# A change to a kernel

A Trainium2 kernel in raw Bass. Each change is traced through the code before it is run; then its result is given, and at the end why.

## The inputs

From the reference program:

~~~python
D_MODEL = 2048
BATCH = 1
SEQ = 256
DEPTH = 1
ATTN_HEAD_DIM = 64
D_ATTN = D_MODEL // 2
N_ATTN_HEADS = D_ATTN // ATTN_HEAD_DIM
ROT_DIM = ATTN_HEAD_DIM // 4
ROPE_THETA = 500000.0
DILATED_PATTERNS = ((128, 1), (512, 4), (2048, 16))
ATTN_BLOCK = 128
SSM_HEAD_DIM = 64
D_SSM = D_MODEL // 2
N_SSM_HEADS = D_SSM // SSM_HEAD_DIM
SSM_GROUPS = 4
SSM_STATE = 128
CONV_WIDTH = 4
SSD_CHUNK = 128
D_CONV = D_SSM + 2 * SSM_GROUPS * SSM_STATE
DT_MIN = 1e-3
DT_MAX = 1e-1
D_MIX = D_ATTN + D_SSM
D_IN = 3 * D_ATTN + D_SSM + D_CONV + N_SSM_HEADS
N_MEM = 256
N_CROSS_HEADS = 4
CROSS_HEAD_DIM = 128
D_CROSS = N_CROSS_HEADS * CROSS_HEAD_DIM
D_FF = 4 * D_MODEL
EPS = 1e-6
PLE_DIM = 256
RMS_EPS = 1e-6
N_HEADS = 16
QK_NOPE_DIM = 128
QK_ROPE_DIM = 64
V_HEAD_DIM = 128
QK_HEAD_DIM = QK_NOPE_DIM + QK_ROPE_DIM
Q_LORA_RANK = 768
KV_LORA_RANK = 512
ROPE_THETA_2 = 10000.0
Q_BLOCK = 128
D_RNN = D_MODEL
RNN_BLOCKS = 16
RNN_BLOCK_DIM = D_RNN // RNN_BLOCKS
LRU_C = 8.0
def setup_inputs(seed=0):
    out = dict(first_inputs(seed))
    for name, value in second_inputs(seed + 1).items():
        if name != "x":
            out[name + "_2"] = value
    return out
def setup_inputs(seed=0):
    import zlib
    import numpy as np
    out = dict(_drawn_inputs(seed))
    spreads = {}
    factors = {'g_q': 4.307,
     'g_k': 3.848,
     'g_attn_out': 3.756,
     'conv_b': 3.072,
     'g_ssm_out': 4.007,
     'g_cross': 8.0,
     'g_mem': 8.0,
     'g_cq': 8.0,
     'g_ck': 8.0,
     'g_mlp': 2.855,
     'b_gate_2': 62.296,
     'q_norm_2': 8.0,
     'kv_norm_2': 5.996,
     'conv_b_2': 41.584,
     'b_rg_a_2': 200.0,
     'b_rg_x_2': 64.0,
     'ple_norm_2': 200.0,
     'w_rg_a_2': 64.0,
     'w_rg_x_2': 7.306,
     'lru_lambda_2': 60.336,
     'ffn_norm_2': 8.0,
     'w_peer_q_2': 4.476,
     'peer_subkeys_2': 4.473,
     'peer_u_2': 4.93,
     'peer_v_2': 4.438,
     'p_2': 6.385,
     'w_ple_gate_2': 8.0,
     'w_ple_proj_2': 6.396}
    for name, (base, spread) in spreads.items():
        noise = np.random.default_rng([zlib.crc32(name.encode()), seed]).standard_normal(out[name].shape)
        drawn = base * np.exp(spread * noise) if base else spread * noise
        out[name] = jnp.asarray(drawn.astype(out[name].dtype))
    for name, factor in factors.items():
        out[name] = (out[name] * factor).astype(out[name].dtype)
    return out
~~~

## The kernel

This version passes the check below. Parts that the changes do not touch are left out, as marked.

~~~python
from contextlib import ExitStack
import numpy as np
import concourse.bass as bass
from concourse import mybir
F32 = mybir.dt.float32
U32 = mybir.dt.uint32
I32 = mybir.dt.int32
R32 = mybir.dt.float32r
ALU = mybir.AluOpType
ACT = mybir.ActivationFunctionType
AXX = mybir.AxisListType.X
NEG = -1e30
EPS = 1e-6
T = 256
UNIT = 1024
NRAW = 3
NPAIR = 5
CONSTS = [("ident", 128), ("ones", 128), ("rot2", 128), ("triu", 128), ("sel1", 7), ("mask", 384),
          ("iota", 16), ("invf", 8), ("eps", 1), ("eps128", 1), ("minus_half", 1)]
VECS = [("g_mix", 16), ("g_cross", 16), ("g_mem", 16), ("g_mlp", 16), ("attn_norm", 16), ("ffn_norm", 16),
# ... lines 21 to 25 left out
LAYERS = [("w_ck", 4, 8, 128, 2, False), ("w_cv", 4, 4, 256, 4, True), ("w_v", 8, 4, 256, 4, True),
          ("w_qk", 16, 4, 256, 4, True), ("w_dt", 1, 8, 128, 2, False), ("w_xbc", 16, 8, 128, 2, False),
          ("w_z", 8, 8, 128, 2, False), ("w_out", 16, 8, 128, 2, False), ("w_cq", 4, 8, 128, 2, False),
          ("w_co", 16, 4, 256, 1, False), ("w_up0", 32, 8, 128, 2, False), ("w_down0", 16, 8, 128, 4, False),
          ("w_up1", 32, 8, 128, 2, False), ("w_down1", 16, 8, 128, 4, False), ("w2_low", 11, 8, 128, 2, False),
          ("w2_xr", 16, 8, 128, 2, False), ("w2_yr", 16, 8, 128, 2, False), ("w2_gr", 16, 8, 128, 2, False),
          ("w2_ga", 16, 8, 128, 2, False), ("w2_rnn_o", 16, 8, 128, 2, False), ("w2_uq", 24, 6, 128, 1, False),
# ... lines 33 to 38 stand in the diff
    for name, n in items:
        out[name] = (at, n)
        at += n
    return out, at
class Layer:
# ... lines 44 to 49 stand in the diff
        self.order = [(b, p) for b in range(self.blocks) for p in range(self.parts)]
        if self.name in LATE:
            self.order[:6] = [(b, p) for p in range(2) for b in range(3)]
    def after(self, unit, j):
        return self.done0 + (unit - self.unit0) * self.per + j + 1
    def done(self, c):
        b, j = divmod(c, self.per)
        return self.after(self.unit0 + self.order.index((b, self.parts - 1)), j)
# ... lines 58 to 76 left out
SQ = counted([("mem", 2), ("ssm3", 1), ("g_mlp", 16), ("q_norm", 2), ("kv_norm", 1), ("ple_norm", 8)])
# ... lines 78 to 80 left out
NORM = counted([("mem", 1), ("g_mix", 1), ("attn", 1), ("ssm0", 1), ("ssm1", 1), ("ssm2", 1), ("ssm3", 1), ("g_cross", 1), ("g_mlp", 1), ("attn_norm", 1),
# ... lines 82 to 86 left out
RXN = {"mem": 1, "g_mix": 2, "g_cross": 3, "g_mlp": 4, "attn_norm": 5, "ffn_norm": 6, "ple_norm": 7}
NORMED = counted([(n, 16) for n in ("g_mix", "g_cross", "g_mlp", "attn_norm", "ffn_norm", "ple_norm")])
CAUSAL = ((0, 128), (128, 256))
class Engine:
    def __init__(self, e, own=None):
        self.e, self.own, self.n, self.met, self.last = e, own, 0, {}, None
    def wait_ge(self, sem, n):
        if n > self.met.get(id(sem), 0):
            self.met[id(sem)] = n
            self.e.wait_ge(sem, n)
    def prev(self):
        if self.last is not None:
            self.wait_ge(*self.last)
    def done(self, ins, sig=None):
        if sig is None:
            self.n += 1
            sig = (self.own, self.n)
        ins.then_inc(sig[0], 1)
        self.last = sig
# ... lines 106 to 108 left out
def drain(g):
    for _ in g:
        pass
# ... lines 112 to 127 left out
def build(nc, A, out):
    ctx = ExitStack()
    with ctx:
        def sb(name, shape, dt=F32):
            return ctx.enter_context(nc.sbuf_tensor(name, shape, dt))
        def sem(name):
            return ctx.enter_context(nc.semaphore(name))
        co, ncon = offsets(CONSTS)
        vo, nvec = offsets(VECS)
        L, NUNITS = stream()
        STREAM = [A[n[:5]][int(n[5:])] if n[:5] in ("w2_uk", "w2_uv") else A[n][b * a.parts + p]
                  for n, a in L.items() for b, p in a.order]
        X = sb("X", [128, 16, T])
        with nc.sbuf_tensor("HF", [128, 2, 16 * T], F32) as HF:
            pass
        HS = sb("HS", [128, 2, 16 * T], R32)
        with nc.sbuf_tensor("BIG", [128, 20480], F32) as BIG:
            pass
        BIGR = sb("BIGR", [128, 20480], R32)
# ... lines 147 to 149 left out
        HL = sb("HL", [128, NPAIR, 2, UNIT], R32)
# ... lines 151 to 156 left out
        TMP = sb("TMP", [128, 2, 1024])
# ... lines 158 to 160 left out
        KEEP = sb("KEEP", [128, 4, T])
# ... lines 162 to 164 left out
        RX, CX = KEEP[:, 2, :], KEEP[:, 3, :]
        PS = [ctx.enter_context(nc.psum_tensor(f"ps{i}", [128, 512], F32)) for i in range(8)]
        norm_bank, tr_bank, out_bank = PS[3][:, :], PS[6][:, :], PS[7][:, :]
        def bank(L, c):
            return PS[(L.chunk0 + c) % 3][:, :]
# ... lines 170 to 181 left out
        def bigr(o, n):
            return BIGR[:, o:o + n * T].rearrange("p (c t) -> p c t", t=T)
        def tmp(i):
            return TMP[:, i, :].rearrange("p (c t) -> p c t", t=T)
        hs = [HS[:, j, :].rearrange("p (c t) -> p c t", t=T) for j in range(2)]
# ... lines 187 to 192 stand in the diff
        pin = [HS[:, 0, 2048:2560].rearrange("p (c t) -> p c t", t=T),
               HS[:, 0, 2560:3072].rearrange("p (c t) -> p c t", t=T)]
        MEM = chunks(16384, 16)
        QT, QK = chunks(0, 8), chunks(0, 16)
        VT = big(4096, 2048).rearrange("p (i d) -> p i d", i=2)
# ... lines 198 to 232 left out
        Q2 = [BIGR[:, o:o + T] for o in (7680, 7936, 10496, 10752)]
        KHI, KLO = bigr(19712, 1)[:, 0, :], bigr(19968, 1)[:, 0, :]
        os_ = [bigr(0, 16), HS[:, :, :].rearrange("p a b -> p (a b)")[:, 2048:6144].rearrange("p (c t) -> p c t", t=T)]
# ... lines 236 to 269 left out
        last = [3, pair[2], pair[3], 4, 0, 1, 2, 3, pair[2], pair[3]]
        NG = len(gathers)
        def buffer(q):
            return q % 4 if q < 16 else early[(q - 16) % 10] if q < NG - 10 else last[q - NG + 10]
# ... lines 274 to 293 left out
        s_hi, s_lo, s_mm = sem("unit_high"), sem("unit_low"), sem("products_done")
        s_bank = [sem(f"bank{i}_evacuated") for i in range(3)]
# ... lines 296 to 299 left out
        s_nhi, s_nlo, s_rx = sem("normed_high"), sem("normed_low"), sem("rstd_ready")
        s_rb = sem("head_rstd_ready")
        s_v, s_a = sem("vector_op"), sem("scalar_op")
# ... lines 303 to 306 left out
        s_acs, s_acshi, s_acslo = sem("decay_sums"), sem("decay_sums_high"), sem("decay_sums_low")
        s_zs, s_conv, s_silu = sem("z_silu"), sem("conv_done"), sem("xbc_silu")
        s_seg, s_segx, s_ssw, s_sst = sem("segments"), sem("segments_exp"), sem("ssd_weights"), sem("ssd_gated")
        s_memhi, s_memlo = sem("mem_high"), sem("mem_low")
        s_half, s_mxa, s_mxs = sem("rms_scaled"), sem("attn_cut"), sem("ssm_cut")
# ... lines 312 to 317 stand in the diff
        s_yhi, s_ys = sem("y_high"), sem("y_cut")
        s_low, s_lowhi, s_lowcut = sem("low_scaled"), sem("low_high"), sem("low_cut")
        s_kr, s_qp = sem("kr_roped"), sem("qp_roped")
        s_ohi, s_mixin, s_mixhi, s_mix = (sem("o_high"), sem("mix_in"), sem("mix_high"),
                                                sem("mix_cut"))
# ... lines 323 to 340 left out
        def sig_bank(L, c):
            g = L.chunk0 + c
            return s_bank[g % 3], g // 3 + 1
# ... lines 344 to 352 left out
        def sync(e):
# ... lines 354 to 359 left out
            for u in range(NRAW, NUNITS):
# ... lines 361 to 363 left out
                if u in (4, 5):
                    for i in (2 * u - 8, 2 * u - 7):
                        e.dma_start(X[:, 4 * i:4 * i + 4, :], A["xT"][:, 4 * i:4 * i + 4, :]).then_inc(s_x[i], 16)
                if u == 6:
                    e.dma_start(POSI, A["positions"]).then_inc(s_pos, 16)
                if u == L["w2_low"].unit0 + 6:
                    e.wait_ge(s_mm, L["w_down1"].end())
# ... lines 371 to 375 left out
                if u == L["w_pq"].unit0 + 4:
                    e.wait_ge(s_mm, L["w2_out"].end())
                    e.dma_start(SK, A["subkeys"]).then_inc(s_sk, 16)
                if u == L["w2_pp"].unit0 + 4:
                    e.wait_ge(s_mm, L["w_pq"].end())
# ... lines 381 to 387 left out
        def gpsimd(e):
            g = Engine(e, s_g)
            def square_sums(name, m, n=16):
                for c in range(0, n, m):
# ... lines 392 to 394 left out
                    for j in range(m):
# ... lines 396 to 399 left out
                        else:
                            g.done(e.tensor_tensor(NSUM[:, :], NSUM[:, :], sq[:, j, :], ALU.add), sig)
            for i in range(8):
# ... lines 403 to 409 left out
                elif i < 4:
                    g.done(e.tensor_tensor(RS[:, 0, :], MEM[:, i, :], MEM[:, i, :], ALU.mult))
                    g.prev()
                    g.done(e.tensor_tensor(NSUM[:, :], NSUM[:, :], RS[:, 0, :], ALU.add))
                else:
                    g.done(e.tensor_tensor(NSUM[:, :], NSUM[:, :], tmp(1)[:, i - 4, :], ALU.add),
# ... lines 416 to 422 left out
            def chunk_sums(name, groups, m):
                for j in range(groups):
                    g.wait_ge(s_psq, PSQ[name] + j + 1)
                    for c in range(m):
                        sig = (s_padd, PSQ[name] + j + 1) if c == m - 1 else None
                        if j + c == 0:
                            continue
                        g.prev()
                        g.done(e.tensor_tensor(NSUM[:, :], tmp(0)[:, 0, :] if (j, c) == (0, 1) else NSUM[:, :], tmp(j)[:, c, :],
                                               ALU.add), sig)
# ... lines 433 to 443 left out
            for q, (table, n, k) in enumerate(gathers):
                i, h = divmod(n, 8)
                slot, count, before = place[q]
# ... lines 447 to 453 left out
                elif slot >= 4:
                    after = pair.index(slot) if slot > 4 else 4
                    e.wait_ge(s_mm, unit_end[L["w2_pp"].unit0 + (after if after < 4 else -1)])
# ... lines 457 to 461 left out
        def tensor(e):
# ... lines 463 to 467 left out
            def mm(o, l, r, start, stop):
                return e.matmul(o, l, r, start=start, stop=stop, skip_group_check=True)
# ... lines 470 to 472 left out
            def bank_done(L, c):
                pe.wait_ge(*sig_bank(L, c))
# ... lines 475 to 477 left out
            def dense(L, src, evac=None, bg=None, norm=None):
                for u in range(L.unit0, L.unit0 + L.units):
                    block, part = L.order[u - L.unit0]
                    pe.wait_ge(s_lo, u + 1)
                    wh, wl = HL[:, u % NPAIR, 0, :], HL[:, u % NPAIR, 1, :]
                    for j in range(L.per):
                        c = block * L.per + j
                        g = L.chunk0 + c
# ... lines 486 to 494 stand in the diff
                                mm(o, xh, wh[:, w], first, False)
                                mm(o, xh, wl[:, w], False, False)
                                p = mm(o, xl, wh[:, w], False, last)
                            else:
                                w = slice(k * L.cw + j * 128, k * L.cw + j * 128 + 128)
                                mm(o, wh[:, w], xh, first, False)
                                mm(o, wh[:, w], xl, False, False)
                                p = mm(o, wl[:, w], xh, False, last)
                        p.then_inc(s_mm, 1)
                        if norm is not None and u == L.unit0:
                            norm()
                        if part == L.parts - 1:
                            if evac is not None:
                                evac(c)
                            have[L.name] = c + 1
                    if L.tokens or u < L.unit0 + L.units - 1:
                        step(bg)
            def normed(name):
                def src(k):
                    pe.wait_ge(s_nlo, NORMED[name] + k + 1)
                    return hs[0][:, k, :], hs[1][:, k, :]
                return src
            def cut_by(x, sem, count):
# ... lines 518 to 523 stand in the diff
                    pe.wait_ge(s_nfree, n)
                pe.wait_ge(s_square, q + 1)
                for k in range(m):
                    p = mm(norm_bank[:, 0:T], con("ones"), sq[:, k, :], first and k == 0, last and k == m - 1)
                p.then_inc(s_sq, 1)
            def norm_end(name, groups=16):
                pe.wait_ge(s_padd, PSQ[name] + groups)
                pe.wait_ge(s_nfree, NORM[name])
                mm(norm_bank[:, 0:T], con("ones"), NSUM[:, :], True, True).then_inc(s_nsum, 1)
# ... lines 533 to 538 left out
            def mem_sum():
                pe.wait_ge(s_con, 16)
                pe.wait_ge(s_padd, PSQ["mem"] + 1)
                mm(norm_bank[:, 0:T], con("ones"), NSUM[:, :], True, False)
                for j in range(2):
                    pe.wait_ge(s_square, SQ["mem"] + j + 1)
                    for k in range(4):
                        p = mm(norm_bank[:, 0:T], con("ones"), tmp(j)[:, k, :], False, j == 1 and k == 3)
                    p.then_inc(s_sq, 1)
            def first():
# ... lines 549 to 556 left out
                columns(RX, RXN["g_mix"], TURN["rx"])
# ... lines 558 to 560 left out
            def head_rstd(nch, k, q):
                score_free(k)
                pe.wait_ge(s_hsquare, q + 1)
                for c in range(nch):
                    p = mm(score_bank(k)[0:nch, 0:T], con("sel1")[:, 3 - c:3 - c + nch], tmp(1)[:, c, :], c == 0, c == nch - 1)
# ... lines 566 to 580 left out
            def softmax_head(name, h, score, P, PT, vl, lo, rows, ahead=2):
# ... lines 582 to 596 left out
                mm(ob[:, 0:T], vl(0), PT[:, 0:T], True, False)
                mm(ob[:, 128:T], vl(1), PT[:, T:T + 128], False, True).then_inc(s_out, 1)
                yield
            def attn(h):
                c, lo = h // 2, 64 * (h % 2)
                def score(b):
                    pe.wait_ge(s_free3, TURN3["qk"] + 2 * (h // 4) + 2)
                    for i, (at, w) in enumerate(CAUSAL):
                        p = mm(b[:, at:at + w], QK[lo:lo + 64, c, i * 128:i * 128 + 128], QK[lo:lo + 64, 8 + c, 0:w],
                               True, True)
                    return p
                if h == 0:
                    bank_done(L["w_v"], 7)
                yield from softmax_head("attn", h, score, AP_[h % 4], APT,
                                        lambda kt: VT[:, kt, h * 64:h * 64 + 64], lo, 64, 3)
            def turned3(src, t):
                pe.wait_ge(s_free3, t)
                for o, x in src:
                    p = tr(o, x)
                p.then_inc(s_turn3, 1)
            def turned(src, t):
                pe.wait_ge(s_tfree, t)
                for j, s in enumerate(src):
# ... lines 620 to 642 left out
            def ssd_head(h):
# ... lines 644 to 659 left out
                mm(score_bank(k)[:, 0:T], sel, ACS_HALVES[1], False, True).then_inc(s_score, 1)
# ... lines 661 to 664 left out
                mm(tr_bank[:, 0:64], BT[:, g * 128:g * 128 + 128], XW, True, True).then_inc(s_turn, 1)
# ... lines 666 to 671 left out
                mm(ob[:, 128:T], PV, ECS[h % 3], False, True).then_inc(s_out, 1)
# ... lines 673 to 752 left out
            def mixers():
                yield from first()
# ... lines 755 to 758 left out
            mem = cut_by(memh, s_memlo, lambda k: k + 1)
# ... lines 760 to 763 left out
            for name in ("w_v", "w_qk", "w_dt", "w_xbc", "w_z"):
                dense(L[name], normed("g_mix"), None, g_bg)
# ... lines 766 to 773 left out
            def ending():
# ... lines 775 to 779 left out
                drain(g_bg)
# ... lines 781 to 784 left out
            drain(g_end)
# ... lines 786 to 788 left out
            def cross(h):
# ... lines 790 to 794 left out
                bank_done(L["w_cv"], 3)
                bank_done(L["w_cq"], h)
                for i in range(2):
                    p = mm(score_bank(k)[:, i * T:i * T + T], CQ[:, h, i * 128:i * 128 + 128], CK[:, h, :], True, True)
# ... lines 799 to 801 left out
                for i in range(2):
                    p = mm(norm_bank[:, 2 * h + i:2 * h + i + 1], tmp(0)[:, h, i * 128:i * 128 + 128], con("ones")[:, 0:1], True,
# ... lines 804 to 816 left out
                for kt in range(2):
                    p = mm(out_bank[:, 0:T], CV[:, kt, h * 128:h * 128 + 128], CPT[:, kt * T:kt * T + T], kt == 0, kt == 1)
# ... lines 819 to 821 left out
            dense(L["w_cq"], normed("g_cross"), evac_cq, g_cr, lambda: norm_end("g_cross"))
            drain(g_cr)
            def mlp_squares():
                yield
                for c in range(16):
                    ones(NORM["g_mlp"], SQ["g_mlp"] + c, sq_slot(c, 1), 1, c == 0, c == 15)
                    if c % 2:
                        yield
# ... lines 830 to 837 stand in the diff
                    while xr[0] < c0 + 4:
                        yield
                    yield
                    for c in range(c0, c0 + 4):
                        k = SCORE["rglru"] + c
# ... lines 843 to 845 left out
                        mm(score_bank(k)[:, 0:T], WRG[:, c * 128:c * 128 + 128], XR[:, c, :], True, True)
                        mm(score_bank(k)[:, T:2 * T], WRG[:, 2048 + c * 128:2048 + c * 128 + 128], XR[:, c, :], True,
# ... lines 848 to 855 left out
            dense(L["w2_xr"], normed("attn_norm"), evac_xr, g_rg)
            dense(L["w2_yr"], normed("attn_norm"), None, g_rg)
            drain(g_rg)
            dense(L["w2_gr"], normed("attn_norm"))
            dense(L["w2_ga"], normed("attn_norm"))
            def rope2(k, buf):
                score_free(k)
                mm(score_bank(k)[:, 0:T], con("rot2"), buf, True, True).then_inc(s_score, 1)
            def low_norms():
                yield from rms_steps("q_norm", 0, [4, 2], 0, 6)
                yield from rms_steps("kv_norm", 0, [4], 0, 4)
                bank_done(L["w2_low"], 10)
                rope2(SCORE["kr"], KR[:, 0, :])
            g_low = low_norms()
            dense(L["w2_rnn_o"], cut_by(ys, s_ys, lambda k: k // 4 + 1), None, g_low)
            drain(g_low)
            dense(L["w2_uq"], cut_by(cqs, s_lowcut, lambda k: (k + 1) // 2 + 1))
            low = cut_by(cks, s_lowcut, lambda k: (k + 1) // 2 + 5)
            def mla(h):
                def score(b):
                    pe.wait_ge(s_qp, h // 2 + 1)
                    pe.wait_ge(s_kr, 1)
                    bank_done(L["w2_uq"], h)
                    bank_done(L[f"w2_uk{h // 2}"], h % 2)
                    for i, (at, w) in enumerate(CAUSAL):
                        mm(b[:, at:at + w], QN[:, h, i * 128:i * 128 + 128], K2[:, h, 0:w], True, False)
                        mm(b[:, at:at + w], Q2[h % 4][:, i * 128:i * 128 + 128], KHI[:, 0:w], False, False)
                        p = mm(b[:, at:at + w], Q2[h % 4][:, i * 128:i * 128 + 128], KLO[:, 0:w], False, True)
                    return p
                def value(kt):
                    bank_done(L[f"w2_uv{h // 2}"], kt)
# ... lines 887 to 889 left out
            for i in range(8):
                dense(L[f"w2_uk{i}"], low)
                bank_done(L["w2_uq"], 16 + i)
# ... lines 893 to 897 left out
            dense(L["w2_ao"], cut_by(os_, s_ofree, lambda k: OUTS["mla"] + k + 1), None, g_ml)
            def rows():
# ... lines 900 to 905 left out
                columns(RX, RXN["ffn_norm"], TURN["ffn"])
                yield
            g_row = rows()
            dense(L["w2_out"], cut_by(mix, s_mix, lambda k: k + 1), None, g_row)
            def scoring():
                for h in range(8):
# ... lines 912 to 915 left out
                    bank_done(L["w_pq"], 2 * h + 1)
                    score_free(k)
                    for i in range(2):
                        for c in (2 * h, 2 * h + 1):
                            o = i * 256 + c % 2 * 128
                            p = mm(score_bank(k)[:, o:o + 128], PQ[:, c % 8, i * 128:i * 128 + 128],
# ... lines 922 to 933 left out
            drain(g_sc)
# ... lines 935 to 994 left out
            mm(norm_bank[:, 0:T], con("ones"), sq_slot(15, 1)[:, 0, :], False, True).then_inc(s_nsum, 1)
        @block.scalar
        def scalar(e):
# ... lines 998 to 1009 left out
            def copy(o, i, sig=None):
                s.prev()
                s.done(e.copy(o, i), sig)
            def bank_done(L, c):
                s.wait_ge(*sig_bank(L, c))
            def high(u):
                if made[0] <= u < NUNITS:
# ... lines 1017 to 1019 left out
                    if u >= NPAIR:
                        s.wait_ge(s_mm, unit_end[u - NPAIR])
                    copy(HL[:, u % NPAIR, 0, 0:n], RAW[:, u % NRAW, 0:n], (s_hi, u + 1))
            def dense(L, evac=None, bg=None):
                for u in range(L.unit0, L.unit0 + L.units):
                    block, part = L.order[u - L.unit0]
                    if L.name != "w2_pp" or u + 4 < L.unit0 + L.units:
                        high(u + 4)
                    if part == L.parts - 1:
                        for c in range(block * L.per, block * L.per + L.per):
                            if evac is not None:
                                evac(c)
                            have[L.name] = c + 1
                    if L.tokens or u < L.unit0 + L.units - 1:
                        step(bg)
# ... lines 1035 to 1054 left out
            def norm_end(name, L=None):
# ... lines 1056 to 1058 left out
                s.wait_ge(s_nlo, NORMED[name] + 16)
# ... lines 1060 to 1071 left out
            def first():
# ... lines 1073 to 1173 left out
            def rms_steps(name, n, src, sizes, j0, r, div, half, halves, hi, sem, war, t0=0):
                sem_sq, q = (s_psq, PSQ[name]) if name in PSQ else (s_square, SQ[name] + j0)
                for j, m in enumerate(sizes):
                    act(tmp((j + t0) % 2)[:, 0:m, :], src[:, 4 * j:4 * j + m, :], ACT.Square, (sem_sq, q + j + 1))
# ... lines 1178 to 1187 left out
                for j, (c, m) in enumerate(rms_groups(hi.shape[1])):
                    s.wait_ge(s_half, half + j + 1)
                    copy(hi[:, c:c + m, :], tmp((j + halves) % 2)[:, 0:m, :], (sem, half + j + 1))
# ... lines 1191 to 1286 left out
            def evac_v(c):
                block, i = divmod(c, 2)
                s.wait_ge(s_mm, L["w_v"].done(c))
                s.wait_ge(s_tfree, TURN["rx"] + 1)
                act(VT[:, i, 256 * block:256 * block + 256], bank(L["w_v"], c)[:, 0:256], ACT.Identity, sig_bank(L["w_v"], c),
                    scale=SM[:, 289 + i:290 + i])
            def evac_z(c):
                if c % 2:
                    bank_done(L["w_z"], c)
                    act(Z[:, c - 1:c + 1, :], Z[:, c - 1:c + 1, :], ACT.Silu, (s_zs, c // 2 + 1))
            def evac_qk(c):
                block, i = divmod(c, 2)
                G, a = divmod(block, 2)
                s.wait_ge(s_mm, L["w_qk"].done(c))
                if G >= 2:
                    s.wait_ge(s_turn3, TURN3["qk"] + 2 * G - 2)
                act(TG[G % 2][:, 512 * i + 256 * a:512 * i + 256 * a + 256], bank(L["w_qk"], c)[:, 0:256], ACT.Identity,
                    sig_bank(L["w_qk"], c), scale=SM[:, 289 + i:290 + i])
            def evac_cv(c):
                block, i = divmod(c, 2)
                s.wait_ge(s_mm, L["w_cv"].done(c))
                s.wait_ge(s_tfree, TURN["mem"] + 1)
                act(CV[:, i, 256 * block:256 * block + 256], bank(L["w_cv"], c)[:, 0:256], ACT.Identity,
                    sig_bank(L["w_cv"], c), scale=SM[:, 291 + i:292 + i])
# ... lines 1311 to 1321 left out
            def ending():
# ... lines 1323 to 1327 left out
                drain(g_bg)
                yield
                s.wait_ge(s_mxs, 8)
                bank_done(L["w_ck"], 3)
# ... lines 1332 to 1334 left out
            drain(g_end)
# ... lines 1336 to 1339 left out
            def cross(h):
# ... lines 1341 to 1343 left out
                bank_done(L["w_cq"], h)
# ... lines 1345 to 1356 left out
                copy(CPT, tr_bank, (s_tfree, t + 1))
                yield
                s.wait_ge(s_out, OUTS["cross"] + h + 1)
                copy(cx[0][:, h, :], out_bank[:, 0:T], (s_cxhi, h + 1))
# ... lines 1361 to 1366 left out
            drain(g_cr)
            dense(L["w_co"], residual("g_mlp", L["w_co"]))
            norm_end("g_mlp", L["w_up0"])
            s.wait_ge(s_mm, L["w_co"].end())
            for half in range(2):
# ... lines 1372 to 1378 stand in the diff
                if half:
                    s.wait_ge(s_hid, 64)
                dense(L[f"w_down{half}"], residual("attn_norm", L["w_down1"]) if half else None)
            norm_end("attn_norm", L["w2_low"])
            s.wait_ge(s_lin, 2)
# ... lines 1384 to 1415 left out
            def y_high(n):
                s.wait_ge(s_ym, n + 1)
                copy(ys[0][:, 4 * n:4 * n + 4, :], XR[:, 4 * n:4 * n + 4, :], (s_yhi, n + 1))
            def evac_yr(c):
                if c % 4 == 1 and c > 4:
                    y_high(c // 4 - 1)
                if c % 4 == 3:
                    bank_done(L["w2_yr"], c)
# ... lines 1424 to 1427 left out
            drain(g_rg)
            def gate(L, G_, o, n):
                def evac(c):
                    bank_done(L, c)
# ... lines 1432 to 1437 left out
            s.wait_ge(s_mm, L["w2_ga"].end())
# ... lines 1439 to 1446 left out
            drain(g_low)
            s.wait_ge(s_mm, L["w2_rnn_o"].end())
            bank_done(L["w2_rnn_o"], 15)
            def evac_uq(c):
                s.wait_ge(s_mm, L["w2_uq"].done(c))
                copy(QN[:, c, :] if c < 16 else QP[:, c - 16, :], bank(L["w2_uq"], c)[:, 0:T], sig_bank(L["w2_uq"], c))
            dense(L["w2_uq"], evac_uq)
            def key(L, i):
                def evac(c):
                    s.wait_ge(s_mm, L.done(c))
                    copy(K2[:, 2 * i + c, :], bank(L, c)[:, 0:T], sig_bank(L, c))
                return evac
            def value(L, i):
                def evac(c):
                    s.wait_ge(s_mm, L.done(c))
                    copy(V2[c][:, 256 * i:256 * i + 256], bank(L, c)[:, 0:256], sig_bank(L, c))
# ... lines 1463 to 1478 left out
            s.wait_ge(s_mm, L["w2_ao"].end())
# ... lines 1480 to 1513 left out
            def evac_pq(c):
                s.wait_ge(s_mm, L["w_pq"].done(c))
# ... lines 1516 to 1520 left out
            drain(g_sc)
            s.wait_ge(s_mm, L["w_pq"].end())
            s.wait_ge(s_p, 16)
            copy(pin[0], PTF, (s_phi, 1))
            def evac_pr(c):
                s.wait_ge(s_mm, L["w2_pp"].done(c))
# ... lines 1527 to 1559 left out
            for j in range(4):
# ... lines 1561 to 1563 left out
                for c in range(4 * j, 4 * j + 4):
                    act(hg[0][:, c, :], X[:, c, :], ACT.Identity, (s_nhi, NORMED["ple_norm"] + c + 1),
                        scale=vec("ple_norm", c))
            s.wait_ge(s_nlo, NORMED["ple_norm"] + 16)
            s.wait_ge(s_sq, SQ["ple_norm"] + 8)
            act(RX, PS[7][:, 0:T], ACT.Sqrt, (s_nfree, NORM["ple_norm"] + 1), bias=con("eps"), scale=1.0 / 2048)
            def evac_pg(c):
                bank_done(L["w2_pg"], c)
# ... lines 1572 to 1576 left out
                act(OUT[:, c, :], X[:, c, :], ACT.Identity, (s_xg, c + 1), scale=vec("final_norm", c))
# ... lines 1578 to 1582 left out
        def vector(e):
# ... lines 1584 to 1596 left out
            def tt(o, a, b, op, sig=None):
                v.prev()
                v.done(e.tensor_tensor(o, a, b, op), sig)
            def stt(o, a, s, b, op0, op1, sig=None):
                v.prev()
                v.done(e.scalar_tensor_tensor(out=o, in0=a, scalar=s, in1=b, op0=op0, op1=op1), sig)
            def copy(o, i, sig=None):
                v.prev()
                v.done(e.tensor_copy(o, i), sig)
# ... lines 1606 to 1614 left out
            def bank_done(L, c):
                v.wait_ge(*sig_bank(L, c))
# ... lines 1617 to 1627 left out
            def dense(L, evac=None, bg=None):
                for u in range(L.unit0, L.unit0 + L.units):
                    unit[0] = u
                    block, part = L.order[u - L.unit0]
                    if L.name != "w_cq" and (L.name != "w2_pp" or u + 3 < L.unit0 + L.units):
                        low(u + 3)
                    if part == L.parts - 1:
                        for c in range(block * L.per, block * L.per + L.per):
                            if evac is not None:
                                evac(c)
                            have[L.name] = c + 1
                    if L.name == "w_cq":
                        low(u + 3)
                    if L.tokens or u < L.unit0 + L.units - 1:
                        step(bg)
            def scaled(o, L, c, sig=None, rows=128):
                v.wait_ge(s_mm, L.done(c))
                tt(o, bank(L, c)[0:rows, 0:T], RX[0:rows, :], ALU.mult, sig or sig_bank(L, c))
            def normed_low(name, c):
                n = NORMED[name] + c + 1
                hi, lo = hn_of(name)
                v.wait_ge(s_nhi, n)
                stt(lo[:, c, :], X[:, c, :], vec(name, c), hi[:, c, :].bitcast(F32), ALU.mult, ALU.subtract, (s_nlo, n))
            def norm_end(name, L=None):
# ... lines 1652 to 1654 left out
                    low(L.unit0 + 4)
                else:
                    ahead()
                v.wait_ge(s_nfree, NORM[name] + 1)
# ... lines 1659 to 1664 stand in the diff
                    add_x(L, c)
                    if c:
                        normed_low(name, c - 1)
                return evac
            def columns(c0, t):
                v.wait_ge(s_turn, t + 1)
                copy(SM[:, c0:c0 + 2], tr_bank[:, 0:256:128], (s_tfree, t + 1))
            def first():
# ... lines 1673 to 1684 left out
                copy(POS, POSI)
                for j, ph in enumerate((0.25, 0.0)):
# ... lines 1687 to 1689 left out
                    ts(TURNS, ANG, float(np.float32(1 / (2 * np.pi))), ph, ALU.mult, ALU.add)
                    ts(TURNS, TURNS, 12582912.0, None, ALU.add)
                    ts(TURNS, TURNS, 12582912.0, None, ALU.subtract)
                    for cst in (6.28125, 0.0019340515136718750, 1.2556659146e-06):
                        stt(ANG, TURNS, -cst, ANG, ALU.mult, ALU.add)
                    ts(ANG, ANG, float(np.float32(ph * 2 * np.pi)), float(np.float32(np.pi)), ALU.add, ALU.min)
# ... lines 1696 to 1700 left out
                copy(CS4[:, 0, :, 8:16], CS4[:, 0, :, 0:8])
                copy(CS4[:, 1, :, 8:16], CS4[:, 1, :, 0:8])
# ... lines 1703 to 1708 left out
            def prepared(G):
# ... lines 1710 to 1712 left out
                total(SS, TMP[:, 0, :].rearrange("p (a d) -> p a d", d=64), ALU.add, False)
                t = SS.rearrange("p (i a) -> p i a", i=2)
                ts(t[:, :, 0:4], t[:, :, 0:4], 64 * EPS, None, ALU.add)
                ts(t[:, :, 4:8], t[:, :, 4:8], 1.0 / 64, EPS, ALU.mult, ALU.add, (s_gsum, G + 1))
# ... lines 1717 to 1729 left out
                tt(h[:, :, :, 0:16], RP[0], RP[1], ALU.add, (s_qkr, G + 1))
# ... lines 1731 to 1734 left out
            def softmax_head(name, h, P, ring, scale, ahead=2):
# ... lines 1736 to 1739 left out
                stt(P[:, 0:384], score_bank(k)[:, 0:384], scale, con("mask"), ALU.mult, ALU.add, sig_score(k))
# ... lines 1741 to 1846 left out
            def rms_steps(name, n, src, sums, r, gain, half, halves, hi, lo, sem, j0):
# ... lines 1848 to 1855 left out
                for j in range(len(groups) + lag):
                    if j < len(groups):
                        c0, m = groups[j]
                        buf = tmp((j + halves) % 2)
# ... lines 1860 to 1863 left out
                    if i >= 0:
                        c0, m = groups[i]
                        v.wait_ge(s_halfhi, half + i + 1)
# ... lines 1867 to 1930 left out
            def mixers():
                yield from first()
# ... lines 1933 to 1935 left out
            for i in range(4):
                for c in range(4 * i, 4 * i + 4):
                    v.wait_ge(s_memhi, c + 1)
                    stt(memh[1][:, c, :], MEM[:, c, :], vec("g_mem", c), memh[0][:, c, :].bitcast(F32), ALU.mult, ALU.subtract,
# ... lines 1940 to 1950 left out
            def conv(L, n, o, w, b, sig):
                scaled(CX, L, n)
                ts(o, CX, w(3), b, ALU.mult, ALU.add)
                for j in (1, 2, 3):
                    stt(o[:, j:T], CX[:, 0:T - j], w(3 - j), o[:, j:T], ALU.mult, ALU.add, sig if j == 3 else None)
# ... lines 1956 to 1958 left out
            def evac_dt(c):
                scaled(DT, dt, c, None, 16)
                ts(DT, DT, vec("dt_bias")[0:16, :], None, ALU.add)
            def evac_ck(c):
                v.wait_ge(s_mm, L["w_ck"].done(c))
                tt(CK[:, c, :], bank(L["w_ck"], c)[:, 0:T], KEEP[:, 0, :], ALU.mult, sig_bank(L["w_ck"], c))
# ... lines 1965 to 1975 left out
            def ending():
# ... lines 1977 to 1981 left out
                drain(g_bg)
# ... lines 1983 to 1986 left out
            drain(g_end)
# ... lines 1988 to 1992 left out
            def cross(h):
# ... lines 1994 to 1999 left out
                ts(d[:, 6:8], norm_bank[:, 2 * h:2 * h + 2], 128 * EPS, None, ALU.add, None, (s_cqadd, h + 1))
# ... lines 2001 to 2020 left out
            drain(g_cr)
            dense(L["w_co"], residual("g_mlp", L["w_co"]))
            norm_end("g_mlp", L["w_up0"])
            for half in range(2):
                up, down = L[f"w_up{half}"], L[f"w_down{half}"]
# ... lines 2026 to 2032 stand in the diff
                dense(down, residual("attn_norm", down) if half else lambda c: add_x(down, c))
            norm_end("attn_norm", L["w2_low"])
            ts(NSP, vec("lam", 0, 16), -1.0, None, ALU.mult)
            drain(log1p_exp(NSP, *[SM[:, 272 + 16 * i:288 + 16 * i] for i in range(4)], 2))
            ts(NSP, NSP, -8.0, None, ALU.mult)
            dense(L["w2_low"], lambda c: scaled(LOW[:, c, :], L["w2_low"], c))
            def rglru():
                for c0 in range(0, 16, 4):
# ... lines 2041 to 2057 left out
                    stt(RM, tmp(1), 1.0, RM, ALU.add, ALU.mult, (s_rgs, n))
# ... lines 2059 to 2065 left out
                    for j in range(4):
                        scan(XR[:, c0 + j, :], RA[:, j, :], RI[:, j, :], ALU.mult, ALU.add, (s_y, c0 + j + 1))
# ... lines 2068 to 2097 left out
            drain(g_rg)
            dense(L["w2_gr"], evac_gr)
            dense(L["w2_ga"], lambda c: scaled(GA_[:, c, :], L["w2_ga"], c))
            def rope2(k, buf, sig=None):
# ... lines 2102 to 2105 left out
                tt(buf, buf, CS1[:, 0, :], ALU.mult)
                tt(buf, buf, rt, ALU.add, sig)
            def low_norms():
# ... lines 2109 to 2111 left out
                copy(KHI, KR[:, 0, :])
                tt(KLO, KR[:, 0, :], KHI.bitcast(F32), ALU.subtract, (s_kr, 1))
            def evac_yo(c):
                v.wait_ge(s_mm, L["w2_rnn_o"].done(c))
                v.wait_ge(s_gate, c + 1)
                tt(GR[:, c, :], GR[:, c, :], bank(L["w2_rnn_o"], c)[:, 0:T], ALU.mult, sig_bank(L["w2_rnn_o"], c))
            g_low = low_norms()
            dense(L["w2_rnn_o"], evac_yo, g_low)
            drain(g_low)
# ... lines 2121 to 2137 left out
            def evac_ao(c):
                v.wait_ge(s_mm, L["w2_ao"].done(c))
# ... lines 2140 to 2202 left out
            def arrived(q):
                slot, count, _ = place[q]
                v.wait_ge(s_row[slot], 16 * count)
# ... lines 2206 to 2295 left out
            drain(g_ex)
# ... lines 2297 to 2447 left out
~~~

## The check

Each version is built for the chip and then run in the instruction-level simulator with its race detector on. The run must end, and the outputs must be finite and agree with the reference within bounds. A version can fail by a data race, a semaphore race, a deadlock, NaN or inf, wrong values, a read of memory that it has not written, or a refusal by the build. The simulator fills memory that was never written with NaN and refuses most reads of bytes that still belong to an earlier tile.

## Change 1, to the kernel above

~~~diff
--- before.py
+++ after.py
@@ -33,6 +33,7 @@
           *UKV, ("w2_ao", 16, 8, 128, 2, False),
           ("w2_out", 16, 8, 128, 2, False), ("w_pq", 16, 8, 128, 2, False), ("w2_pp", 16, 2, 512, 1, False),
           ("w2_pg", 16, 8, 128, 2, False)]
+WIDE = ("w_up0", "w_down0", "w_up1", "w_down1")
 LATE = ("w_ck", "w_out", "w2_ao", "w2_pg")
 def offsets(items):
     at, out = 0, {}
@@ -44,6 +45,7 @@
     def __init__(self, row, unit0, chunk0, done0):
         self.name, self.n, self.K, self.cw, self.parts, self.tokens = row
         self.per = 2 if self.tokens else self.cw // 128
+        self.wide = self.name in WIDE
         self.blocks = self.n // self.per
         self.units = self.blocks * self.parts
         self.unit0, self.chunk0, self.done0 = unit0, chunk0, done0
@@ -187,6 +189,8 @@
         mxa, mxs = [bigr(4096, 8), bigr(2048, 8)], [bigr(6144, 8), bigr(18432, 8)]
         memh = [bigr(0, 16), bigr(12288, 16)]
         cx, hid = [bigr(8192, 4), bigr(9216, 4)], [bigr(0, 32), bigr(8192, 32)]
+        hs_pair = HS[:, :, :].rearrange("p j (c t) -> p j c t", t=T)
+        hid_pair = BIGR[:, 0:16384].rearrange("p (j c t) -> p j c t", j=2, t=T)
         cqs = [HS[:, :, :].rearrange("p a b -> p (a b)")[:, o:o + 1536].rearrange("p (c t) -> p c t", t=T) for o in (2048, 3584)]
         ys, cks = [bigr(4096, 16), bigr(0, 16)], [bigr(9472, 4), bigr(8192, 4)]
         mix, hg = [bigr(4096, 16), bigr(11008, 16)], [hs[0], bigr(4096, 16)]
@@ -312,6 +316,7 @@
         s_cxhi = sem("cross_high")
         s_cqsq, s_cqsum, s_cqadd, s_crt = sem("cq_squares"), sem("cq_squares_summed"), sem("cq_means"), sem("cq_roots")
         s_hsq, s_hhi, s_hid = sem("hidden_squared"), sem("hidden_high"), sem("hidden_cut")
+        s_upper, s_relu = sem("upper_half_copied"), sem("hidden_relu")
         s_xr, s_rgm, s_rga, s_rgs, s_rgq, s_y = (sem("xr_conv"), sem("rg_mult"),
                                                        sem("rg_exp"), sem("rg_arg"), sem("rg_sqrt"), sem("rg_scanned"))
         s_gelu, s_ym, s_gin, s_gate = sem("y_gelu"), sem("y_gated"), sem("gate_in"), sem("gate_sigmoid")
@@ -486,9 +491,20 @@
                         if part == 0 and g >= 3:
                             pe.wait_ge(s_bank[g % 3], g // 3)
                         o = bank(L, c)[:, 0:256]
+                        both = bank(L, c).rearrange("p (j t) -> p j t", j=2)
                         for k in range(L.K):
-                            xh, xl = src(part * L.K + k)
+                            x = src(part * L.K + k)
                             first, last = part == 0 and k == 0, part == L.parts - 1 and k == L.K - 1
+                            if L.wide:
+                                w = slice(k * L.cw + j * 128, k * L.cw + j * 128 + 128)
+                                if last:
+                                    mm(o, wl[:, w], x[:, 0, :], False, False)
+                                    p = mm(both, wh[:, w], x, False, True)
+                                else:
+                                    mm(both, wh[:, w], x, first, False)
+                                    p = mm(o, wl[:, w], x[:, 0, :], False, False)
+                                continue
+                            xh, xl = x
                             if L.tokens:
                                 w = slice(k * 256, k * 256 + 256)
                                 xh, xl = xh[:, j * 128:j * 128 + 128], xl[:, j * 128:j * 128 + 128]
@@ -518,6 +534,11 @@
                 def src(k):
                     pe.wait_ge(sem, count(k))
                     return x[0][:, k, :], x[1][:, k, :]
+                return src
+            def pairs(x, sem, count):
+                def src(k):
+                    pe.wait_ge(sem, count(k))
+                    return x[:, :, k, :]
                 return src
             def ones(n, q, sq, m, first, last):
                 if first:
@@ -830,8 +851,8 @@
             g_sq = mlp_squares()
             dense(L["w_co"], cut_by(cx, s_ofree, lambda k: OUTS["cross"] + k + 1), None, g_sq)
             for half in range(2):
-                dense(L[f"w_up{half}"], normed("g_mlp"), None, None, None if half else lambda: drain(g_sq))
-                dense(L[f"w_down{half}"], cut_by(hid, s_hid, lambda k: 32 * half + k + 1))
+                dense(L[f"w_up{half}"], pairs(hs_pair, s_nlo, lambda k: NORMED["g_mlp"] + k + 1), None, None, None if half else lambda: drain(g_sq))
+                dense(L[f"w_down{half}"], pairs(hid_pair, s_hid, lambda k: 32 * half + k + 1))
             dense(L["w2_low"], normed("attn_norm"), None, None, lambda: norm_end("attn_norm"))
             def rglru():
                 for c0 in range(0, 16, 4):
@@ -1372,7 +1393,9 @@
                 up = L[f"w_up{half}"]
                 def evac_up(c):
                     n, buf = 32 * half + c + 1, tmp(c % 2)
-                    bank_done(up, c)
+                    s.wait_ge(s_mm, up.done(c))
+                    copy(buf[:, 3, :], bank(up, c)[:, T:2 * T], (s_upper, n))
+                    s.wait_ge(s_relu, n)
                     act(buf[:, 1, :], buf[:, 0, :], ACT.Square)
                     copy(hid[0][:, c, :], buf[:, 1, :], (s_hhi, n))
                 dense(up, evac_up)
@@ -1659,6 +1682,8 @@
                 recip(RX, RX, (s_rx, RXN[name]))
             def add_x(L, c):
                 v.wait_ge(s_mm, L.done(c))
+                if L.wide:
+                    tt(X[:, c, :], X[:, c, :], bank(L, c)[:, T:2 * T], ALU.add)
                 tt(X[:, c, :], X[:, c, :], bank(L, c)[:, 0:T], ALU.add, sig_bank(L, c))
             def residual(name, L):
                 def evac(c):
@@ -2026,7 +2051,9 @@
                 def evac_up(c):
                     n, buf = 32 * half + c + 1, tmp(c % 2)
                     v.wait_ge(s_mm, up.done(c))
-                    stt(buf[:, 0, :], bank(up, c)[:, 0:T], 0.0, RX, ALU.max, ALU.mult, sig_bank(up, c))
+                    v.wait_ge(s_upper, n)
+                    tt(buf[:, 2, :], bank(up, c)[:, 0:T], buf[:, 3, :], ALU.add, sig_bank(up, c))
+                    stt(buf[:, 0, :], buf[:, 2, :], 0.0, RX, ALU.max, ALU.mult, (s_relu, n))
                     v.wait_ge(s_hhi, n)
                     tt(hid[1][:, c, :], buf[:, 1, :], hid[0][:, c, :].bitcast(F32), ALU.subtract, (s_hid, n))
                 dense(up, evac_up)
~~~

### Trace

1. The hunks, in the diff's order.
- `WIDE` names four layers, and `self.wide` is set in `Layer`.
- `hs_pair` views HS as [128,2,16,256]. `hid_pair` views BIGR 0:16384 as [128,2,32,256].
- Two semaphores appear, `s_upper` and `s_relu`.
- Tensor `dense` gets a wide branch that writes all 512 columns of the chunk bank.
- `pairs` is a new source function, and `w_up*` and `w_down*` use it.
- Scalar `evac_up` copies bank columns 256:512 to row 3 of `tmp(c % 2)`, then waits for `s_relu`.
- Vector `add_x` adds the upper half as well.
- Vector `evac_up` adds bank columns 0:256 and row 3 into row 2, then forms row 0.

2. Do the views name the same bytes as before? `hs[j]` is `HS[:, j, :]` cut into 16 chunks of 256, so `hs_pair[:, j, k, :]` equals `hs[j][:, k, :]`. `hid` is `bigr(0, 32)` and `bigr(8192, 32)`. In `hid_pair`, j steps 32*256 = 8192, so j=1, k=0 starts at 8192. Both match. `x[:, :, k, :]` is [128,2,256], with partitions from dim 0 and steps of 4096 or 8192 elements inside the tensor's row.

3. Is the wide matmul legal? The moving operand has 512 elements and the output has 512 fp32, which is 2048 bytes and exactly one bank. The Trainium skill's TensorE page gives a moving maximum of 128×512 for all dtypes. The stationary slice is 128 columns: cw=128, so `L.per`=1 and j=0, and k=7 gives 896:1024 within UNIT=1024. Both operands come from R32 tensors, as before.

4. Accumulation, `w_up0` chunk 0 (K=8, parts=2).
- Part 0, k=0: `mm(both, wh, x, True, False)` clears the bank's bits and writes 512 columns. `mm(o, wl, x[:, 0, :], False, False)` then adds to columns 0:256.
- k=1..7 repeat this with start False. Part 1, k=0..6 continue, since `first` needs part 0.
- Part 1, k=7 is `last`: `wl` goes first, then `both` with stop True.

The lower half holds wh·xh + wl·xh and the upper half holds wh·xl, so their sum is the old three products. `first` and `last` never coincide, because parts is 2 or 4. The PSUM page says a matmul without the first flag adds where bits are set, and the opening `both` set all 512 columns. `w_down` with K=8, parts=4 has 32 k steps and goes the same way. Its blocks have contiguous parts because these names are not in LATE, so no other chunk opens that bank midway.

5. Completion on PE. For a part that is not last, `p` is the `wl` product; for the last it is `both`. Both are the last matmul issued in the unit, and the TensorE page says matmuls complete in program order. `s_mm` therefore still covers every read of HL and every write of the bank. The increment count is unchanged at one per unit and j.

6. Source readiness. `pairs(hs_pair, s_nlo, NORMED+k+1)` uses the count from `normed`. The low half at k is written after `v.wait_ge(s_nhi, n)`, so both halves exist. For hid, `s_hid` n comes after `s_hhi` n. With half=1, k=0 needs 33, which is chunk 0 of the second half.

7. Could ScalarE and VectorE collide in one bank × quadrant, which the PSUM page makes an error even for two reads? Scalar waits `s_mm` for `up.done(c)`, reads 256:512 and signals `s_upper` n. Vector does `v.wait_ge(s_upper, n)` before its PSUM read, so the two reads are ordered. The PE reuse at g+3 waits `s_bank`, incremented by vector's add, which already follows scalar's read. Neighbouring chunks use other banks.

8. Is there a cycle of waits? For n=1: scalar waits mm, copies, `s_upper`=1, waits `s_relu` 1. Vector waits mm and `s_upper` 1, adds (bank signal), then `stt` gives `s_relu`=1 and vector waits `s_hhi` 1. Scalar squares and copies to reach `s_hhi`=1, and vector finishes with `s_hid`=1. Scalar's `high(u + 4)` is emitted before the evacuation and vector's `low(u + 3)` likewise, so unit supply does not depend on this handshake in a new way. Middle n=33 and last n=64 follow the same pattern, with counts running on through `32 * half + c + 1`. No cycle is found.

9. Write after read in TMP, chunk c against c+2 (same buffer).
- Row 3: scalar rewrites it at c+2 after it waited `s_relu` for c. The `stt` behind that signal ran `v.prev()` on the add that reads row 3.
- Row 2: written and read by vector only, with `prev()` between.
- Row 0: vector rewrites it after `s_hhi` for c, which follows the square.
- Row 1: scalar's square at c+2 waits `s_relu` n+2, issued after vector's subtract for c through the `prev()` chain.

The old guard on row 1 was `bank_done(up, c)`; `s_relu` replaces it with a later event.

10. Do earlier users of rows 2 and 3 survive? The g_mlp squares go through `sq_slot`, whose body is left out. If they lie in TMP, PE reads the last of them in `drain(g_sq)` after unit0's product. Scalar's first row 3 write waits `up.done(0)`, unit 1's last product, so in-order PE completion covers those reads. Vector's row 2 write waits for the same count.
After up1, the attn_norm squares on scalar start behind `s.wait_ge(s_hid, 64)`, which covers every vector read and write of rows 2 and 3. Between up0 and up1, scalar has no evacuation for `w_down0`.

11. New reads of unwritten bytes? Row 3 is written by scalar before vector reads it, under the same `tmp(c % 2)`. Row 2 is written before the `stt`. The upper bank half read by `add_x` is filled only in wide layers, and `if L.wide` limits the read to them: `w_co` passes through `residual` with wide False.

12. Operand rules. `tt(buf2, bank, buf3)` has one PSUM input, and so do both `add_x` adds, which matters because a second PSUM tensor would read as zeros. All start at partition 0. The first `add_x` add carries no signal of its own, so `done` uses `s_v`. The second waits through `prev()` and carries the bank signal, so scalar's residual path still sees finished X. PE cannot reuse the bank until both reads are done.

13. Other layers: `both` is only a view there, and `xh, xl = x` unpacks tuples such as those from `normed` and `cut_by`. Wide layers receive only `pairs` results. `return src` inserted before `pairs` closes `cut_by`, and the old `return src` closes `pairs`. Two more semaphores are small against the 256 on the core, of which some are reserved; the full list is partly left out and cannot be totalled.

14. Weighing: no fault was found. The riskiest new access is scalar's read of the upper bank half beside vector's read of the lower half. It is closed by `v.wait_ge(s_upper, n)` before vector's add and by the bank signal on that add. The sum changes only in rounding order. The forecast is that the version passes, with a small remainder for the hidden `sq_slot`, `act` and builder rules.

Verdict before the run: it passes the check (chance of passing: 90 in 100).

### Result

The version passed the check. It also gave the right result on a Trainium2 chip.

## Why change 1 passed

A near version failed with a data race:

~~~text
RaceCondition: Single-core race (core 0)
READ(TMP) without proper synchronization with prior op WRITE(TMP) which is DVE instruction #730, but this READ is only synchronized with DVE instructions through #729.
Prior Instruction I-32280 : DVE TensorScalarPtr wait:S[bank0_evacuated]>=32 out=[dt.float32@TMP_set:[[2048, 128], [1, 256]]] in=[dt.float32@TMP_set+512:[[2048, 128], [1, 256]], 0, dt.float32@KEEP_set+512:[[1024, 128], [1, 256]]] op0=AluOpType.max reverse0=False op1=AluOpType.mult reverse1=False apply_transpose=False is_tensor_scalar_addr=False is_scalar_tensor_tensor=True is_tensor_tensor_scan=False negate_second_output=False  update:S[vector_op]++1
[cut]
~~~

From that version to this one:

~~~diff
--- before.py
+++ after.py
@@ -317,5 +317,5 @@
         s_cqsq, s_cqsum, s_cqadd, s_crt = sem("cq_squares"), sem("cq_squares_summed"), sem("cq_means"), sem("cq_roots")
         s_hsq, s_hhi, s_hid = sem("hidden_squared"), sem("hidden_high"), sem("hidden_cut")
-        s_upper = sem("upper_half_copied")
+        s_upper, s_relu = sem("upper_half_copied"), sem("hidden_relu")
         s_xr, s_rgm, s_rga, s_rgs, s_rgq, s_y = (sem("xr_conv"), sem("rg_mult"),
                                                        sem("rg_exp"), sem("rg_arg"), sem("rg_sqrt"), sem("rg_scanned"))
@@ -1396,5 +1396,5 @@
                     s.wait_ge(s_mm, up.done(c))
                     copy(buf[:, 3, :], bank(up, c)[:, T:2 * T], (s_upper, n))
-                    bank_done(up, c)
+                    s.wait_ge(s_relu, n)
                     act(buf[:, 1, :], buf[:, 0, :], ACT.Square)
                     copy(hid[0][:, c, :], buf[:, 1, :], (s_hhi, n))
@@ -2054,5 +2054,5 @@
                     v.wait_ge(s_upper, n)
                     tt(buf[:, 2, :], bank(up, c)[:, 0:T], buf[:, 3, :], ALU.add, sig_bank(up, c))
-                    stt(buf[:, 0, :], buf[:, 2, :], 0.0, RX, ALU.max, ALU.mult)
+                    stt(buf[:, 0, :], buf[:, 2, :], 0.0, RX, ALU.max, ALU.mult, (s_relu, n))
                     v.wait_ge(s_hhi, n)
                     tt(hid[1][:, c, :], buf[:, 1, :], hid[0][:, c, :].bitcast(F32), ALU.subtract, (s_hid, n))
~~~

The new code most easily breaks on row 0 of `buf`. Vector writes it with the `stt` and scalar reads it with `act(buf[:, 1, :], buf[:, 0, :], ACT.Square)`.

Before the change, one `stt` both read the bank and wrote row 0, so `sig_bank(up, c)` announced both facts. The change splits this: `tt(buf[:, 2, :], ...)` now carries the bank signal, and the `stt` follows it. A wait for the bank therefore proves only that row 2 is written.

The near version kept `bank_done(up, c)` on scalar. Its message names the DVE write: inputs `TMP_set+512` (row 2) and KEEP, output `TMP_set`, row 0 of the even buffer, waiting on `bank0_evacuated` and updating `vector_op`. The unnamed reader is likely scalar's Square. It was synchronized only through DVE #729, likely the add, while the write is #730.

In this version the `stt` increments `s_relu` and scalar executes `s.wait_ge(s_relu, n)`, so the Square starts after row 0 is complete. The deciding rule, a wait covering only what its signalling instruction and those before it completed, comes from the message and the code.

The bank halves stay safe: `v.wait_ge(s_upper, n)` orders the two engines' reads, which the Trainium skill's PSUM page requires per bank and quadrant.

The trace in hindsight. The forecast was right. Step 8 decided it, since it has the `stt` give `s_relu` before scalar squares. 

Step 9 checks row 0 only for being overwritten too early and credits `s_relu` to row 1. The write-then-read order on row 0, the one the near version broke, is never posed as a question. Step 14 instead ranks the two bank reads as the riskiest access.

Step 10 rested on the left-out `sq_slot`, and step 12's `s_v` on a left-out `Engine` construction; the message's `vector_op` update agrees with the latter. The simulator pass settles the TMP and builder doubts for the checker. The chip run gave the right result separately.

To carry over. When one instruction that both frees a PSUM bank and produces an SBUF result is split in two, check for each waiter on the old signal which of the two facts it relied on, and that its wait follows the instruction now providing it.
